# A change to a kernel

A Trainium2 kernel in raw Bass. Each change is traced through the code before it is run; then its result is given, and at the end why.

## The inputs

From the reference program:

~~~python
D_MODEL = 1024
BATCH = 1
SEQ = 256
DEPTH = 1
HEAD_DIM = 64
ATTN_HEADS = 8
ATTN_WIDTH = ATTN_HEADS * HEAD_DIM
ROPE_DIM = HEAD_DIM // 4
ROPE_THETA = 500000.0
DILATED_PATTERNS = ((128, 1), (512, 4), (2048, 16))
HG_HEADS = 4
HG_EXPAND = 128
HG_VDIM = 128
HG_KDIM = HG_HEADS * HG_EXPAND
HG_WIDTH = HG_HEADS * HG_VDIM
HG_CHUNK = 64
MIX_WIDTH = ATTN_WIDTH + HG_WIDTH
IN_SIZES = (ATTN_WIDTH, ATTN_WIDTH, ATTN_WIDTH, HG_KDIM, HG_KDIM, HG_WIDTH, HG_WIDTH)
IN_COLS = sum(IN_SIZES)
D_FF = 2816
EPS = 1e-6
NEG_INF = -1e30
DEPTH_2 = 2
CHUNK = 64
D_A = D_MODEL // 2
S5_H = 16
S5_G = D_A // S5_H
S5_P = 64
DT_MIN = 1e-3
DT_MAX = 1e-1
D_B = D_MODEL - D_A
POOL_WINDOWS = (2, 4, 8, 16)
POOL_GROUPS = len(POOL_WINDOWS)
POOL_C = D_B // POOL_GROUPS
SB_HEADS = 16
SB_HEAD_DIM = D_MODEL // SB_HEADS
SB_BLOCK = 128
N_EXPERTS = 16
N_EXPERT_GROUPS = 4
EXPERTS_PER_GROUP = N_EXPERTS // N_EXPERT_GROUPS
TOP_K = 2
D_EXPERT = 512
PLE_DIM = 256
LN_EPS = 1e-5
F32 = jnp.float32
def setup_inputs(seed=0):
    out = dict(first_inputs(seed))
    for name, value in second_inputs(seed + 1).items():
        if name != "x":
            out[name + "_2"] = value
    return out
def setup_inputs(seed=0):
    import zlib
    import numpy as np
    out = dict(_drawn_inputs(seed))
    spreads = {}
    factors = {'q_norm': 3.985,
     'k_norm': 4.227,
     's5_lambda_re_2': 64.0,
     's5_b_re_2': 3.438,
     'ffn2_norm': 3.438,
     's5_b_im_2': 6.584,
     's5_c_re_2': 2.778,
     's5_c_im_2': 3.234,
     'ln_ffn_g_2': 2.814,
     'ln_ffn_b_2': 2.954}
    for name, (base, spread) in spreads.items():
        noise = np.random.default_rng([zlib.crc32(name.encode()), seed]).standard_normal(out[name].shape)
        drawn = base * np.exp(spread * noise) if base else spread * noise
        out[name] = jnp.asarray(drawn.astype(out[name].dtype))
    for name, factor in factors.items():
        out[name] = (out[name] * factor).astype(out[name].dtype)
    return out
~~~

## The kernel

This version passes the check below. Parts that the changes do not touch are left out, as marked.

~~~python
from contextlib import ExitStack
import math
import numpy as np
import concourse.bass as bass
from concourse import mybir
from concourse.alu_op_type import AluOpType as ALU
F32 = mybir.dt.float32
I32 = mybir.dt.int32
F32R = mybir.dt.float32r
ACT = mybir.ActivationFunctionType
AX = mybir.AxisListType.X
# ... lines 12 to 18 stand in the diff
TWO_PI = 2 * math.pi
MAGIC = 1.5 * 2.0 ** 23
PARAMS = [("n1", 8), ("nm", 8), ("n2", 8), ("lb", 8), ("hgn", 1), ("qn", 64), ("kn", 64), ("lre", 16),
          ("lim", 16), ("ldt", 16), ("sd", 4), ("ps", 4), ("rb", 16), ("rw", 128), ("bre", 512), ("bim", 512)]
CONSTS = [("ident", 128), ("ones", 128), ("tri", 128), ("strict", 128), ("neg", 128), ("abias", 384),
          ("hgm", 128), ("seg", 256), ("cos", 16), ("sin", 16), ("invc", 64), ("lower", 16), ("iota", 64)]
def offsets(table):
    at, out = 0, {}
    for name, n in table:
        out[name] = (at, n)
        at += n
    return out, at
class Op:
    def __init__(self, eng, fn, after):
        self.eng, self.fn, self.after = eng, fn, after
        self.wanted = False
        self.sem, self.value, self.by = None, None, 1
class Arms:
    def __init__(self, flag, limit, ready):
        self.flag, self.limit, self.ready = flag, limit, ready
        self.arms = ({}, {})
        self.ends = {}
        self.pads = {}
class Queues:
    ENGINES = ("pe", "act", "dve", "pool")
    def __init__(self):
        self.main = {e: [] for e in self.ENGINES + ("sp",)}
        self.q = self.main
    def put(self, eng, fn, *after):
        flat = []
        def add(x):
            if isinstance(x, (list, tuple)):
                for y in x:
                    add(y)
            elif x is not None:
                x.wanted = True
                flat.append(x)
        add(after)
        op = Op(eng, fn, flat)
        (self.main if eng == "sp" else self.q)[eng].append(op)
        return op
    def fixed(self, op, sem, value, by=1):
        op.sem, op.value, op.by = sem, value, by
        return op
    def split(self, flag, limit, ready):
        r = Arms(flag, limit, ready)
        ready.wanted = True
        for e in self.ENGINES:
            self.main[e].append(r)
        return r
    def enter(self, arms, which):
        self.q = arms.arms[which]
        for e in self.ENGINES:
            self.q.setdefault(e, [])
    def leave(self, arms):
        self.q = self.main
        for arm in arms.arms:
            for e in self.ENGINES:
                own = [o for o in arm[e] if o.sem is None]
                if own:
                    own[-1].wanted = True
        arms.ends = {e: Op(e, None, []) for e in self.ENGINES}
        return arms.ends
    def number(self, sems):
        for eng, ops in self.main.items():
            n = 0
            def count(ops, n):
                for op in ops:
                    if op.sem is None and op.wanted:
                        n += 1
                        op.sem, op.value = sems[eng], n
                return n
            for op in ops:
                if isinstance(op, Arms):
                    each = [count(arm[eng], n) for arm in op.arms]
                    n = max(each)
                    op.pads[eng] = [(sems[eng], m, n - m) for m in each]
                    op.ends[eng].sem, op.ends[eng].value = sems[eng], n
                else:
                    n = count([op], n)
# ... lines 99 to 129 left out
def build(nc, a):
    Q = Queues()
    ctx = ExitStack()
    with ctx:
# ... lines 134 to 197 left out
        def act(fn, *after):
            return Q.put("act", fn, *after)
        def dve(fn, *after):
            return Q.put("dve", fn, *after)
# ... lines 202 to 231 left out
        def split_block():
# ... lines 233 to 236 left out
            c = act(lambda e: e.copy(h, x), loaded[n], used.get(n - SPLIT))
# ... lines 238 to 276 left out
        def split2(dst, src, ready, free=None, scale=None):
            h, l = dst
            if scale is None:
                c = act(lambda e: e.copy(h, src), ready, free)
# ... lines 281 to 545 left out
        xt = rms_transpose(x_ready, par("n1"), None, None)
        d = ffn(a["ffn1_w13"], a["ffn1_w2"], 11, xt)
        x_ready = add_acc(None, 0.5, d)
        xt = rms_transpose(x_ready, par("nm"), xt, None)
# ... lines 550 to 565 left out
        proj_T(a["w_hf"], XT3, xt, evac_f)
# ... lines 567 to 652 left out
        for h in range(4):
# ... lines 654 to 668 left out
            k = act(lambda e, h=h, P=P: e.copy(ksT[:, h * 256:h * 256 + 256], P[:, 256:512]), rd[-1])
# ... lines 670 to 672 left out
        for c in range(3):
# ... lines 674 to 682 left out
            if c == 0:
                s = act(lambda e, P=P: e.copy(prev[:, 0:512], P[:, :]), t)
# ... lines 685 to 744 left out
        for i in range(2):
            q3 = qk[i].rearrange("p (t d) -> p t d", t=2)
            for gp in range(2):
# ... lines 748 to 757 left out
                r = act(lambda e, i=i, gp=gp, P=P: e.copy(qkT[i][:, gp * 512:gp * 512 + 512], P[:, :]), t)
# ... lines 759 to 790 left out
        def turn_p(h, ready):
# ... lines 792 to 800 left out
            r = act(lambda e: e.copy(PT[h % NP], P[:, 0:384]), t, pt_free[h % NP])
# ... lines 802 to 835 left out
        xt = rms_transpose(x_ready, par("n2"), None, None)
        d = ffn(a["ffn2_w13"], a["ffn2_w2"], 11, xt)
# ... lines 838 to 864 left out
        def state_space(xt):
# ... lines 866 to 879 left out
            def evac(g, P, d):
                dst = (uT, vT)[g // 2][:, (g % 2) * 512:(g % 2) * 512 + 512]
                got[g] = act(lambda e: e.copy(dst, P[:, :]), d)
                return [got[g]]
            p_last = proj_T(a["ab_in"], XT3, xt, evac)
# ... lines 885 to 929 left out
            def first(j):
# ... lines 931 to 941 left out
                cp = act(lambda e: e.copy(bu, P[:, :]), t, f.get("pe", bufs_free))
# ... lines 943 to 1014 left out
        def stick_breaking(xt):
# ... lines 1016 to 1034 left out
            proj_T(a["sb_q"], XT3, xt, evac_q)
            proj_T(a["sb_k"], XT3, xt, evac_k)
            for h in range(2):
                def evac_v(t, P, d, h=h):
                    r = act(lambda e: e.copy(V3[:, t, h * 512:h * 512 + 512], P[:, :]), d)
                    got["v"].append(r)
                    return [r]
                p_last = proj_tok(a["sb_v"][h], xt, evac_v)
# ... lines 1043 to 1085 left out
                if h % 2 == 0:
                    pvb[0] = bank()
                b, w = pvb[0]
                P = banks[b]
                o_ = slice((h % 2) * 64, (h % 2) * 64 + 64)
                ww = WW[i]
                def go(e):
                    mm(e, P[o_, 0:256], V3[:, 0, hv], ww[:, 0:256], True, False, skip_group_check=True)
                    return mm(e, P[o_, 128:256], V3[:, 1, hv], ww[:, 256:384], False, True, skip_group_check=True)
                t = pe(go, w if h % 2 == 0 else None, ready, got["v"])
                wf[i] = t
                if h % 2:
                    r = split2(both(XT3, lambda x: x[:, h // 2, :]), P[:, 0:256], t, p_last)
                    bank_read[b] = [r]
                    done.append(r)
            ra, rb = {}, {}
            for i in range(18):
                if i < 16:
                    ra[i] = head_a(i)
                if 1 <= i <= 16:
                    rb[i - 1] = head_b(i - 1, ra[i - 1])
                if i >= 2:
                    head_c(i - 2, rb[i - 2])
            return down_proj(a["sb_out"], XT3, done)
        sco, sel, rank, mask, gat = (small(32) for _ in range(5))
        gsc, grk = small(8), small(8)
        wsum = small(2)
        low = con("lower").rearrange("p (i j) -> p i j", i=4)
        def router(xt):
            carve = phase(2048)
            cmp1, cmp2 = carve(128), carve(128)
            b, w = bank()
            P = banks[b]
            rw2 = both((rwh, rwl), lambda x: x.rearrange("p (k e) -> p k e", k=8))
            def go(e):
                for t in range(2):
                    for k in range(8):
                        i = mm3(e, P[:, t * 16:t * 16 + 16], both(XT3, lambda x: x[:, k, t * 128:t * 128 + 128]),
                                both(rw2, lambda x: x[:, k, :]), k == 0, k == 7)
                return i
            t = pe(go, w, xt, rw_ready)
            s = act(lambda e: e.activation(sco, P[:, 0:32], ACT.Sigmoid), t)
            bank_read[b] = [s]
            v4 = sel.rearrange("p (g i) -> p g i", i=4)
            sc3 = sco.rearrange("p (t e) -> p t e", t=2)
            sel3 = sel.rearrange("p (t e) -> p t e", t=2)
            s = dve(lambda e: e.tensor_tensor(sel3, sc3, par("rb").unsqueeze(1).to_broadcast([128, 2, 16]), ALU.add), s)
            m3 = mask.rearrange("p (g i) -> p g i", i=4)
            c1 = cmp1.rearrange("p (g i j) -> p g i j", i=4, j=4)
            c2 = cmp2.rearrange("p (g i j) -> p g i j", i=4, j=4)
            def ranks(v, groups, out, s):
                vj = v.unsqueeze(2).to_broadcast([128, groups, 4, 4])
                vi = v.unsqueeze(3).to_broadcast([128, groups, 4, 4])
                lw = low.unsqueeze(1).to_broadcast([128, groups, 4, 4])
                x, y = c1[:, 0:groups, :, :], c2[:, 0:groups, :, :]
                s1 = dve(lambda e: e.tensor_tensor(x, vj, vi, ALU.is_gt), s)
                s2 = dve(lambda e: e.tensor_tensor(y, vj, vi, ALU.is_equal), s)
                s3 = dve(lambda e: e.tensor_tensor(y, y, lw, ALU.mult), s2)
                s4 = dve(lambda e: e.tensor_tensor(x, x, y, ALU.add), s3)
                return dve(lambda e: e.tensor_reduce(out, x, AX, ALU.add), s4)
            s = ranks(v4, 8, rank.rearrange("p (g i) -> p g i", i=4), s)
            s = dve(lambda e: e.tensor_scalar(mask, rank, 2.0, None, ALU.is_lt), s)
            s = dve(lambda e: e.tensor_tensor(rank, mask, sel, ALU.mult), s)
            s = dve(lambda e: e.tensor_reduce(gsc, rank.rearrange("p (g i) -> p g i", i=4), AX, ALU.add), s)
            s = ranks(gsc.rearrange("p (t g) -> p t g", t=2), 2, grk.rearrange("p (t g) -> p t g", t=2), s)
            s = dve(lambda e: e.tensor_scalar(grk, grk, 1.0, None, ALU.is_lt), s)
            s = dve(lambda e: e.tensor_tensor(m3, m3, grk.unsqueeze(2).to_broadcast([128, 8, 4]), ALU.mult), s)
            s = dve(lambda e: e.tensor_tensor(gat, mask, sco, ALU.mult), s)
            g3 = gat.rearrange("p (t e) -> p t e", t=2)
            s = dve(lambda e: e.tensor_reduce(wsum, g3, AX, ALU.add), s)
            s = dve(lambda e: e.reciprocal(wsum, wsum), s)
            s = dve(lambda e: e.tensor_tensor(g3, g3, wsum.unsqueeze(2).to_broadcast([128, 2, 16]), ALU.mult), s)
            gates_ready = s
            b, w = bank()
            P = banks[b]
            def go(e):
                for t in range(2):
                    i = mm(e, P[:, 0:16], con("ones"), mask.rearrange("p (t e) -> p t e", t=2)[:, t, :], t == 0, t == 1)
                return i
            t = pe(go, w, gates_ready, l_con)
            s = dve(lambda e: e.tensor_reduce(wsum[:, 0:1], P[:, 0:16], AX, ALU.max), t, gates_ready)
            bank_read[b] = [s]
            return gates_ready, dve(lambda e: e.tensor_copy(flag, wsum[:, 0:1]), s)
        def dense_experts(i, xt, gates_ready):
            carve = phase()
            GG, gT = carve(4096), carve(256)
            b, w = bank(4)
            P = banks[b]
            g3 = gat.rearrange("p (t e) -> p t e", t=2)
            def go(e):
                for t in range(2):
                    i = e.transpose(P[0:16, t * 128:t * 128 + 128], g3[:, t, :], ident)
                return i
            t = pe(go, w, gates_ready)
            gt_done = dve(lambda e: e.tensor_copy(gT[0:16, :], P[0:16, 0:256]), t)
            bank_read[b] = [gt_done]
            ready = []
            for ep in range(8):
                b, w = bank(4)
                P = banks[b]
                def go(e, ep=ep, P=P):
                    for k in range(2):
                        x = 2 * ep + k
                        i = mm(e, P[:, k * 256:k * 256 + 256], ident[0:16, x:x + 1].to_broadcast([16, 128]),
                               gT[0:16, :], True, True)
                    return i
                t = pe(go, w, gt_done)
                r = act(lambda e, ep=ep, P=P: e.copy(GG[:, 512 * ep:512 * ep + 512], P[:, :]), t)
                bank_read[b] = [r]
                ready.append(r)
            ffn(a["moe_w13"][i], a["moe_w2"][i], 32, xt, lambda x: (GG[:, 256 * x:256 * x + 256], ready[x // 2]))
        def sparse_experts(i, gates_ready, x_split, ple_done):
            w13, w2 = a["moe_w13"][i], a["moe_w2"][i]
            carve = phase()
            carve(2048)
            Pm = carve(2048, F32R)
            SG = carve(2048, F32R), carve(2048, F32R)
            XG = [(carve(1024, F32R), carve(1024, F32R)) for _ in range(2)]
            at0 = carve.at[0]
            Y = carve(1024, F32R), carve(1024, F32R)
            Pg = place(f"gated{i}", rest + at0, 2048)
            hs, hf = [carve(256) for _ in range(2)], [carve(256) for _ in range(2)]
            HP = [(carve(256, F32R), carve(256, F32R)) for _ in range(2)]
            zero = [pool(lambda e, x=x: e.memset(x.bitcast(F32), 0.0), ple_done) for h in HP for x in h][-1]
            mask2 = mask.rearrange("p (t e) -> p t e", t=2)
            b, w = bank(4)
            P = banks[b]
            def go(e):
                mm(e, P[:, 0:16], con("strict"), mask2[:, 0, :], True, True)
                mm(e, P[:, 16:32], con("ones"), mask2[:, 0, :], True, False)
                return mm(e, P[:, 16:32], con("strict"), mask2[:, 1, :], False, True)
            t = pe(go, w, gates_ready)
            s = dve(lambda e: e.tensor_scalar(rank, mask, -1000.0, 1000.0, ALU.mult, ALU.add), gates_ready)
            s = dve(lambda e: e.tensor_tensor(rank, rank, P[:, 0:32], ALU.add), t, s)
            bank_read[b] = [s]
            P4 = Pm.rearrange("p (t e c) -> p t e c", t=2, e=16)
            Pg4 = Pg.rearrange("p (t e c) -> p t e c", t=2, e=16)
            iota = con("iota").unsqueeze(1).to_broadcast([128, 16, 64])
            oh, og = [], []
            for t in range(2):
                at = rank[:, 16 * t:16 * t + 16].unsqueeze(2).to_broadcast([128, 16, 64])
                gt = gat[:, 16 * t:16 * t + 16].unsqueeze(2).to_broadcast([128, 16, 64])
                oh.append(dve(lambda e, t=t, at=at: e.tensor_tensor(P4[:, t, :, :], iota, at, ALU.is_equal), s, ple_done))
                og.append(dve(lambda e, t=t, gt=gt: e.tensor_tensor(Pg4[:, t, :, :], P4[:, t, :, :].bitcast(F32), gt,
                                                                    ALU.mult), oh[-1]))
            Pm3 = Pm.rearrange("p (t n) -> p t n", t=2)
            Pg3 = Pg.rearrange("p (t n) -> p t n", t=2)
            SG4 = both(SG, lambda x: x.rearrange("p (n t) -> p n t", n=8))
            X2 = both(x_split[0], lambda x: x.rearrange("p (t d) -> p t d", t=2))
            sg_ready = []
            work = [0]
            def work_bank():
                b = 6 + work[0] % 2
                work[0] += 1
                w, bank_read[b] = bank_read[b], []
                return b, w
            def spread_tables(q):
                b, w = bank(4) if q < 2 else bank(4)
                P = banks[b]
                def go(e):
                    for k in range(2):
                        for t in range(2):
                            n = 2 * q + k
                            j = e.transpose(P[:, k * 256 + t * 128:k * 256 + t * 128 + 128],
                                            Pg3[:, t, n * 128:n * 128 + 128], ident)
                    return j
                t = pe(go, w, og)
                r = split2([x[:, q * 512:q * 512 + 512] for x in SG], P[:, :], t)
                bank_read[b] = [r]
                sg_ready.append(r)
                return t
            xg_ready = {}
            def gather(p, half, b=None):
                if b is None:
                    b, w = bank(4)
                else:
                    w, bank_read[b] = bank_read[b], []
                P = banks[b]
                def go(e):
                    for k in range(4):
                        f = slice((4 * half + k) * 128, (4 * half + k + 1) * 128)
                        for t in range(2):
                            for x in range(2):
                                j = mm(e, P[:, k * 128:k * 128 + 128], X2[x][:, t, f],
                                       Pm3[:, t, p * 128:p * 128 + 128], t == 0 and x == 0, t == 1 and x == 1)
                    return j
                t = pe(go, w, oh, x_split[1])
                r = split2([x[:, half * 512:half * 512 + 512] for x in XG[p % 2]], P[:, :], t)
                bank_read[b] = [r]
                xg_ready.setdefault(p, []).append(r)
            for q in range(4):
# ... lines 1277 to 1313 left out
                        j = e.transpose(P[:, c * 128:c * 128 + 128], hf[g % 2][:, c * 128:c * 128 + 128], ident)
                    return j
                t = pe(go, h_ready[g])
                part = slice(64 * r, 64 * r + 64)
                t_ready[g] = split2(both(HP[r], lambda x: x.rearrange("p (c n) -> p c n", c=2)[:, :, part]),
                                    P[:, 0:256].rearrange("p (c n) -> p c n", c=2)[:, :, part], t, zero)
                bank_read[b] = [t_ready[g]]
            def down(g):
                blk = Block(w2[g])
                W = blk.view(c=2)
                hp = both(HP[(g // 2) % 2], lambda x: x.rearrange("p (c n) -> p c n", c=2))
                def go(e):
                    for c in range(2):
                        for h in range(2):
                            j = mm3(e, banks[4 + h][:, :], both(hp, lambda x: x[:, c, :]),
                                    both(W, lambda x: x[:, c, h * 512:h * 512 + 512]), g % 4 == 0 and c == 0,
                                    g % 4 == 3 and c == 1)
                    return j
                d = pe(go, blk.here, t_ready[g], (y_free if g == 0 else y_ready[g // 4 - 1]) if g % 4 == 0 else None)
                blk.done(d)
                if g % 4 == 3:
                    y_ready[g // 4] = [split2([x[:, h * 512:h * 512 + 512] for x in Y], banks[4 + h][:, :], d,
                                              spread_at[0] or turned) for h in range(2)]
            def spread(p):
                def go(e):
                    for t in range(2):
                        for h in range(2):
                            j = mm3(e, banks[2 * t + h][:, :], both(SG4, lambda x: x[:, p, t * 128:t * 128 + 128]),
                                    both(Y, lambda x: x[:, h * 512:h * 512 + 512]), p == 0, p == 7)
                    return j
                spread_at[0] = pe(go, y_ready[p], sg_ready, acc_free if p == 0 else None)
            for g in range(32):
                u = up(g, 0)
                if g:
                    turn_h(g - 1)
                pump()
                if g % 4 == 1 and g > 4:
                    spread(g // 4 - 1)
                u = up(g, 1)
                hidden(g, u)
                pump()
                if g % 4 in (1, 2) and g < 28:
                    gather(g // 4 + 1, g % 4 - 1, up_bank[g - 1])
                if g:
                    down(g - 1)
                    pump()
            turn_h(31)
            down(31)
            pump()
            spread(7)
        def ple_term(i, ple, xt):
            d1 = down_proj(a["ple_gate"][i], XT3, xt, 0)
            bp = Block(a["p"][i])
            p3 = bp.view(k=2)
            d2 = down_proj(a["ple_proj"][i], p3, [bp.here], 4, 2)
            out = []
            for b in range(4):
                dst = ple[:, b * 512:b * 512 + 512]
                s = act(lambda e, b=b, dst=dst: e.activation(dst, banks[b][:, :], ACT.Sigmoid), d1)
                bank_read[b] = [s]
                m = dve(lambda e, b=b, dst=dst: e.tensor_tensor(dst, dst, banks[4 + b][:, :], ALU.mult), s, d2)
                bank_read[4 + b] = [m]
                x = X3[:, b // 2, (b % 2) * 512:(b % 2) * 512 + 512]
                out.append(dve(lambda e, x=x, dst=dst: e.scalar_tensor_tensor(x, x, ALPHA, dst, ALU.mult, ALU.add), m))
            bp.done(m)
            pump()
            return out
        def experts(i, xt, gates_ready, flag_ready, x_split, ple_done):
            arms = Q.split(flag[0:1, 0:1], CAP + 1, flag_ready)
            kept = dict(state), dict(used), dict(split_done), [list(x) for x in bank_read], list(turn), list(pool_turn)
            Q.enter(arms, 0)
            sparse_experts(i, gates_ready, x_split, ple_done)
            last = state["use"] - 1
            after = dict(state)
            Q.enter(arms, 1)
            state.update(kept[0])
            for x in (used, split_done):
                x.clear()
            used.update(kept[1])
            split_done.update(kept[2])
            bank_read[:] = kept[3]
            turn[:], pool_turn[:] = kept[4], kept[5]
            hs_read[:], hf_read[:], ht_read[:] = [ple_done] * 4, [ple_done] * 4, [ple_done] * 4
            dense_experts(i, xt, gates_ready)
            pump()
            assert state == after, (state, after)
            ends = list(Q.leave(arms).values()) + [used[last]]
            bank_read[:] = [ends] * 8
            hs_read[:], hf_read[:], ht_read[:] = [None] * 4, [None] * 4, [None] * 4
            return ends
        for i in range(2):
            xt = transposes(X3, x_ready, None, None)
            if i == 0:
                d, xn_free = state_space(xt)
            else:
                d, xn_free = stick_breaking(xt), x_ready
            x_ready = add_acc(ALPHA, None, d, xt)
            x_ready = layer_norm(2 * i, x_ready, xn_free)
            XL = place(f"x_low{i}", rest, 2048, F32R)
            xt = transposes(X3, x_ready, None, None)
            gates_ready, flag_ready = router(xt)
            x_split = (XNr, XL), split2((XNr, XL), Xs, x_ready)
            ple = place(f"ple{i}", rest + 2048 + 256, 2048)
            ple_done = ple_term(i, ple, [xt, x_split[1]])
            pool_share[0] = 4
            ends = experts(i, xt, gates_ready, flag_ready, x_split, ple_done)
            pool_share[0] = 0
            x_ready = add_acc(None, 1.0, ends)
            x_ready = layer_norm(2 * i + 1, x_ready, ends)
        s_out = sem("d_out")
        Q.fixed(Q.put("sp", lambda e: e.dma_start(a["out"], X3), x_ready), s_out, 16, 16)
        Q.number(sems)
        block = ctx.enter_context(nc.Block())
        @block.sync
        def _(e):
            Q.emit("sp", e)
            e.wait_ge(s_out, 16)
        @block.tensor
        def _(e):
            Q.emit("pe", e)
        @block.scalar
        def _(e):
            Q.emit("act", e)
        @block.vector
        def _(e):
            Q.emit("dve", e)
        @block.gpsimd
        def _(e):
            Q.emit("pool", e)
def _constants():
    f = np.float32
    c = {}
    i, j = np.arange(128)[:, None], np.arange(128)[None, :]
    c["ident"] = np.eye(128, dtype=f)
    c["ones"] = np.ones((128, 128), f)
    c["tri"] = (i >= j).astype(f)
    c["strict"] = (i < j).astype(f)
    c["neg"] = np.where(i < j, 0.0, -1e30).astype(f)
    def bias(dist):
        n = ((dist >= 0) & (dist <= 128)).astype(int) + ((dist >= 0) & (dist % 4 == 0)) + ((dist >= 0) & (dist % 16 == 0))
        return np.where(n > 0, np.log(np.maximum(n, 1)), -1e30).astype(f)
    c["abias"] = np.concatenate([bias(i - j), bias(128 + i - j), bias(i - j)], axis=1)
    c["hgm"] = ((i <= j) & (i // 64 == j // 64)).astype(f)
    c["seg"] = np.broadcast_to((np.arange(256) % 64 != 0).astype(f), (128, 256))
    inv = f(500000.0) ** (-np.arange(0, 16, 2, dtype=f) / f(16))
    ang = (np.arange(256, dtype=f)[:, None] * inv[None, :]).astype(f)
    c["cos"] = np.cos(ang).astype(f).reshape(2, 128, 8).transpose(1, 0, 2).reshape(128, 16)
    c["sin"] = np.sin(ang).astype(f).reshape(2, 128, 8).transpose(1, 0, 2).reshape(128, 16)
    w = np.array([2, 4, 8, 16])[:, None]
    c["invc"] = np.broadcast_to((1.0 / np.minimum(np.arange(16)[None, :] + 1, w)).astype(f).reshape(1, 64), (128, 64))
    k = np.arange(4)
    c["lower"] = np.broadcast_to((k[None, :] < k[:, None]).astype(f).reshape(1, 16), (128, 16))
    c["iota"] = np.broadcast_to(np.arange(64, dtype=f), (128, 64))
    return np.concatenate([np.asarray(c[n], f).reshape(128, w_) for n, w_ in CONSTS], axis=1)
def _layout(inp):
    x = {k: np.asarray(v) for k, v in inp.items()}
    def colpart(v, k):
        return v.reshape(k, 128).T
    def cols(w, n):
        K, N = w.shape
        return w.reshape(K // 128, 128, N // n, n).transpose(2, 1, 0, 3).reshape(N // n, 128, K // 128 * n)
    def rows(w, k):
        K, N = w.shape
        return w.reshape(K // 128 // k, k, 128, N).transpose(0, 2, 1, 3).reshape(K // 128 // k, 128, k * N)
    def ffn(w1, w3):
        n = w1.shape[1] // 128
        return np.stack([cols(w, 128).reshape(n, 128, 8, 128) for w in (w1, w3)], axis=3).reshape(n, 128, 2048)
# ... lines 1481 to 1544 left out
~~~

## The check

Each version is built for the chip and then run in the instruction-level simulator with its race detector on. The run must end, and the outputs must be finite and agree with the reference within bounds. A version can fail by a data race, a semaphore race, a deadlock, NaN or inf, wrong values, a read of memory that it has not written, or a refusal by the build. The simulator fills memory that was never written with NaN and refuses most reads of bytes that still belong to an earlier tile.

## Change 1, to the kernel above

~~~diff
--- before.py
+++ after.py
@@ -12,7 +12,7 @@
 T = 256
 D = 1024
 ALPHA = 4 ** 0.25
-CAP = 64
+CAP = 0
 RAW = 4
 SPLIT = 4
 SCOLS = 2048
~~~

### Trace

1. The diff has one hunk: `CAP = 64` becomes `CAP = 0`. Among the printed lines CAP is used only in `Q.split(flag[0:1, 0:1], CAP + 1, flag_ready)`, so the limit of the two arms goes from 65 to 1. No printed buffer, bank or shape takes its size from CAP.

2. Do sizes in the sparse arm follow CAP? `Pm = carve(2048, F32R)`, `iota` with 64 columns and `slice(64 * r, 64 * r + 64)` are literals. That arm is still built with its old shapes, and `assert state == after` compares the same counts as before. No build change appears.

3. Which arm runs? `flag` is the maximum over `P[:, 0:16]`, the column sums of `mask` over 2 x 128 tokens. Each token picks 2 of 16 experts, so the sum over experts is 512 and the largest count is at least 32. Arm 0 needs a count under the limit: previously at most 64, now 0. The `Arms` emission is left out, but the order limit, sparse, dense fits "less than the limit takes arm 0". Hence both layers run `dense_experts`. An exact small integer against 1 poses no number problem.

4. Does the dense arm compute the same sum? Each token's gates are transposed: `P[0:16, t * 128:...]`, 2 x 128 columns, then copied to `gT[0:16, :]`. For ep = 0, x = 0 and 1; for ep = 3, x = 6 and 7; for ep = 7, x = 14 and 15. The stationary operand is `ident[0:16, x:x+1]` broadcast to [16, 128], so all 128 output partitions receive gate row x. Two 256-column outputs fill 512 fp32, exactly one 2 KiB bank. GG receives columns 512*ep to 512*ep+511, ending at 4096, its carved size.

5. Are unwritten bytes of gT read? Only partitions 0 to 15 are written, and the matmul reads `gT[0:16, :]`, all 256 columns. Non-selected experts hold zero because `gat = mask * sco` is normalised. Dropping those terms in the sparse arm and multiplying them by zero here are equal.

6. Block counts: FFN width 2816 is 22 slices of 128 and is called with 11, two slices per step. Experts have 16 * 512 / 128 = 64 slices, called with 32. Sparse `up(g, 0)` and `up(g, 1)` for 32 g agree. The gate callback covers x = 0..15; the helper's mapping from step to x is in left-out lines.

7. Can GG overwrite `ple` or XL while they are in use? `ple` sits at rest + 2304 for 2048 columns, so overlap with GG is plausible. The first ACT write of GG waits for `t`, which waits `gt_done`, a DVE copy queued after all four `scalar_tensor_tensor` reads of ple. The Trainium skill's PSUM page calls the Vector queue strict FIFO; completion of the later copy, signalled through its semaphore, follows those reads. XL's writers precede `d1`, through `ple_term(i, ple, [xt, x_split[1]])`, and DVE's `m` waits on d2 and on `s`, hence d1. The dense arm does not read XL. This closes.

8. Banks: `bank(4)` returns the stored readers as `w`, including `bank_read[4 + b] = [m]` from ple_term; `pe(go, w, gates_ready)` waits on them. Each GG bank records `[r]`. The PE write and ACT read of a bank are therefore ordered. `experts` restores `bank_read[:] = kept[3]`, so arm 1 does not inherit arm 0's waits.

9. Semaphore values at the join: `each = [count(arm[eng], n) ...]`, `n = max(each)`, and the pad is `n - m`. For example, start 100, sparse 180, dense 150 gives a pad of 30 and an end value of 180. `leave` marks the last non-fixed op of each arm as wanted. Whether the pad increment follows completion is in left-out lines, as is how SP loads wait for blocks used inside an arm. `used` is restored before the second arm and `used[last]` is added to `ends`. The printed bookkeeping treats both arms alike.

10. Scratch buffers: `hs_read[:], hf_read[:], ht_read[:] = [ple_done] * 4, ...` orders the dense ffn's scratch after ple. Afterwards `bank_read[:] = [ends] * 8` covers either arm, and `add_acc(None, 1.0, ends)` waits on all engines.

11. The forecast is that the kernel becomes slower and still correct. The riskiest access is ACT's first GG write over ple, closed by its PE wait on `gt_done`. The remaining doubt is the unseen padding and ffn code, exercised now on every run.

Verdict before the run: it passes the check (chance of passing: 84 in 100).

### Result

The version failed with a data race.

~~~text
RaceCondition: Single-core race (core 0)
WRITE(p5_4352_126) without proper synchronization with prior op READ(ple0_105) which is DVE instruction #544, but this WRITE is only synchronized with DVE instructions through #543.
Prior Instruction I-23031 : DVE TensorScalarPtr wait:S[used2]>=25 out=[dt.float32@Xs_52_set+1536:[[2048, 128], [1, 512]]] in=[dt.float32@Xs_52_set+1536:[[2048, 128], [1, 512]], 1.4142135623730951, dt.float32@ple0_105_set+1536:[[2048, 128], [1, 512]]] op0=AluOpType.mult reverse0=False op1=AluOpType.add reverse1=False apply_transpose=False is_tensor_scalar_addr=False is_scalar_tensor_tensor=True is_tensor_tensor_scan=False negate_second_output=False  update:S[e_dve]++1
Current Instruction I-23406 : DVE TensorCopy wait:S[e_pe]>=100 out=[dt.float32@p5_4352_126_set:[[256, 16], [1, 256]]] in=[dt.float32@pb4_set:[[512, 16], [1, 256]]]  update:S[e_dve]++1
~~~

## Trying a fix

The message sets a DVE TensorCopy writing 256 columns on 16 partitions, `gt_done`'s write of `gT`, against DVE #544, the last `scalar_tensor_tensor`, which reads `ple` from column 1536. `ple` spans rest + 2304 to 4352; assuming `phase()` starts at rest, `gT` spans 4096 to 4352. The copy waits only on `t` (`e_pe` at 100), which waits on `gates_ready` and bank readers, covering DVE only through #543. Queue order does not prove #544's completion. `CAP = 0` sets it off by sending 32 or more tokens to the dense arm. The repair must supply completion of `ple_done` before the first dense scratch write. Waiting at `gt_done` also covers `GG`, whose ACT writes follow it through PE. The sparse arm's `zero` and `oh` already wait so.

~~~diff
--- before.py
+++ after.py
@@ -1167,5 +1167,5 @@
             bank_read[b] = [s]
             return gates_ready, dve(lambda e: e.tensor_copy(flag, wsum[:, 0:1]), s)
-        def dense_experts(i, xt, gates_ready):
+        def dense_experts(i, xt, gates_ready, ple_done):
             carve = phase()
             GG, gT = carve(4096), carve(256)
@@ -1178,5 +1178,5 @@
                 return i
             t = pe(go, w, gates_ready)
-            gt_done = dve(lambda e: e.tensor_copy(gT[0:16, :], P[0:16, 0:256]), t)
+            gt_done = dve(lambda e: e.tensor_copy(gT[0:16, :], P[0:16, 0:256]), t, ple_done)
             bank_read[b] = [gt_done]
             ready = []
@@ -1395,5 +1395,5 @@
             turn[:], pool_turn[:] = kept[4], kept[5]
             hs_read[:], hf_read[:], ht_read[:] = [ple_done] * 4, [ple_done] * 4, [ple_done] * 4
-            dense_experts(i, xt, gates_ready)
+            dense_experts(i, xt, gates_ready, ple_done)
             pump()
             assert state == after, (state, after)
~~~

The copy now waits for all four `ple` reads, and the PE and ACT work that fills `GG` inherits that order. The waited operations precede the arms and are already marked wanted by the sparse arm, so no count, pad or space total changes and no cycle forms. A second fault in the left-out `ffn` or arm emission could still have been hidden behind this one, but `hs_read`, `hf_read` and `ht_read` already carry `ple_done`. Chance of passing: 87 in 100.

The patched version passed the check.

The run confirms that `ple_done` at `gt_done` supplies the missing order; the patched version was not run on a chip. It cures the fault, keeps `CAP = 0` and gives up only overlap of the copy with the last `ple` read. "sending 32 or more tokens to the dense arm" is false: 32 bounds the largest expert's count, and all 256 tokens go there. Nor do the printed bank readers reach #543: the copy reads `pb4`, and `bank_read[4]` holds the `m` of b = 0. The likelier source is the wait that #544 itself carries, `S[used2]>=25`: its own `m`, queued just before it, is the last one and is given to `bp.done(m)`, so later DVE work is ordered after #543 but not after #544. That `phase()` starts at rest remains an assumption about left-out lines; the message itself shows the overlap.

## Why change 1 failed

The rule comes from the message: a DVE write needs synchronization with an earlier DVE read of the same bytes, and queue order does not count. With `CAP = 64` the run likely took the sparse arm, where `zero` and `oh` name `ple_done`.

Harm on a chip is unclear. The Trainium skill's page "VectorE: DVE Perf Modes" says that an instruction that is not held can start before the pipeline has emptied. The stale values it reports come from a read after a write, while here a write follows a read.

The trace in hindsight. Step 7 found the overlap with `ple` but asked only whether `GG` could overwrite it. It made `gt_done`, "a DVE copy queued after all four `scalar_tensor_tensor` reads of ple", the guard without asking where that copy itself writes.

The step used strict FIFO on DVE to place the later copy's completion after the reads, which holds for `GG` behind `gt_done`'s semaphore, but it is not sufficient synchronization for that copy's own write. The printed code adds explicit same-engine dependencies in chains such as `ranks`, and the sparse arm gives `ple_done` to the DVE operation `oh`. `dense_experts` took no `ple_done` argument, which pointed at the gap; only the `hs_read`, `hf_read` and `ht_read` lists carried it. Step 11 named the `GG` write as the riskiest access and so missed `gT` again, and its forecast of "still correct" was false. The patched version adds no wait of its own to the `GG` copies and passes: order through `gt_done` is enough for them. The runs do not show that the `GG` write was unordered before.

Steps 3, 4 and 6 hold in their counts: a largest expert load of at least 32, `GG` ending at 4096, and 32 steps of two slices.

To carry over. When a constant moves the run to another branch, lay out every scratch buffer of that branch, small ones included, against live buffers, and look for an explicit wait on the last reader even where reader and writer share the Vector engine.
